# A change to a kernel

A Trainium2 kernel in raw Bass. Each change is traced through the code before it is run; then its result is given, and at the end why.

## The inputs

From the reference program:

~~~python
D_MODEL = 1024
BATCH = 1
SEQ = 256
DEPTH = 4
CHUNK = 64
N_MIXERS = 3
HEAD_DIM = 64
N_HEADS = D_MODEL // HEAD_DIM
D_FF = -(-8 * D_MODEL // (3 * 256)) * 256
RMS_EPS = 1e-6
ROPE_THETA = 10000.0
RW_DECAY_LORA = max(32, int(round(1.8 * D_MODEL ** 0.5 / 32)) * 32)
RW_AAA_LORA = max(32, int(round(1.8 * D_MODEL ** 0.5 / 32)) * 32)
RW_MV_LORA = max(32, int(round(1.3 * D_MODEL ** 0.5 / 32)) * 32)
RW_GATE_LORA = max(32, int(round(0.6 * D_MODEL ** 0.8 / 32)) * 32)
RW_GN_EPS = HEAD_DIM * 1e-5
SB_QBLOCK = 128
DS_TOPK_MAX = 256
DS_IDX_HEADS = 8
DS_IDX_DIM = 64
DS_QBLOCK = CHUNK
DS_IN_WIDTH = 3 * D_MODEL + DS_IDX_HEADS * DS_IDX_DIM + DS_IDX_DIM + DS_IDX_HEADS
N_RWKV = (DEPTH + 2) // 3
N_SB = (DEPTH + 1) // 3
N_DSA = DEPTH // 3
DEPTH_2 = 2
N_HEADS_A = 8
N_HEADS_B = 8
D_A = N_HEADS_A * HEAD_DIM
D_B = N_HEADS_B * HEAD_DIM
D_MIX = D_A + D_B
D_IN = 4 * D_A + 4 * D_B
DILATED_PATTERNS = ((128, 1), (512, 4), (2048, 16))
MOBA_BLOCK = 256
def setup_inputs(seed=0):
    out = dict(first_inputs(seed))
    for name, value in second_inputs(seed + 1).items():
        if name != "x":
            out[name + "_2"] = value
    return out
def setup_inputs(seed=0):
    import zlib
    import numpy as np
    out = dict(_drawn_inputs(seed))
    spreads = {}
    factors = {'norm_mix': 2.905,
     'norm_ffn': 3.805,
     'rw_w1': 8.0,
     'rw_w2': 8.0,
     'rw_a0': 3.064,
     'rw_v0': 8.0,
     'rw_v1': 3.494,
     'rw_v2': 3.455,
     'rw_k_k': 5.496,
     'rw_k_a': 3.096,
     'rw_ln_w': 7.155,
     'rw_ln_b': 6.515,
     'ds_q_norm': 8.0,
     'ds_k_norm': 8.0,
     'pre_norm_gain_2': 3.163,
     'post_norm_gain_2': 19.067,
     'b_ada_2': 3.278}
    for name, (base, spread) in spreads.items():
        noise = np.random.default_rng([zlib.crc32(name.encode()), seed]).standard_normal(out[name].shape)
        drawn = base * np.exp(spread * noise) if base else spread * noise
        out[name] = jnp.asarray(drawn.astype(out[name].dtype))
    for name, factor in factors.items():
        out[name] = (out[name] * factor).astype(out[name].dtype)
    return out
~~~

## The kernel

This version passes the check below. Parts that the changes do not touch are left out, as marked.

~~~python
from contextlib import ExitStack
import numpy as np
import concourse.bass as bass
from concourse import mybir
ALU = mybir.AluOpType
ACT = mybir.ActivationFunctionType
F32 = mybir.dt.float32
F32R = mybir.dt.float32r
I32 = mybir.dt.int32
AX_X = mybir.AxisListType.X
P = 128
D = 1024
S = 256
KD = D // P
FF = 2816
HD = 64
EPS = 1e-6
GN_EPS = HD * 1e-5
NEG = -1e30
GONE = -3e38
RAW = 3
SLOT = 2048
# ... lines 23 to 25 left out
def const_table():
# ... lines 27 to 30 left out
    def add(name, a):
        parts.append((name, np.asarray(a, np.float32)))
# ... lines 33 to 67 left out
    pos = np.arange(S, dtype=np.float32)
    inv = (1.0 / (np.float32(10000.0) ** (np.arange(h, dtype=np.float32) / np.float32(h)))).astype(np.float32)
    ang = (pos[None, :] * inv[i % h][:, None]).astype(np.float32)
# ... lines 71 to 78 stand in the diff
    cnt = ((dl >= 0) & (dl <= 128)) * 1 + ((dl >= 0) & (dl % 4 == 0)) * 1 + ((dl >= 0) & (dl % 16 == 0)) * 1
    dil = np.where(cnt > 0, 8.0 * np.log(np.maximum(cnt, 1)), NEG)
    cau = np.where(dl >= 0, 0.0, NEG)
    vis = np.where(k2 < (q2 // 64 + 1) * 64, 0.0, NEG)
    for name, a in (("dil", dil), ("cau", cau), ("vis", vis)):
        add(name, np.concatenate([a[:P, :P], a[P:, :]], 1))
    off, at = {}, 0
# ... lines 86 to 88 left out
    return np.ascontiguousarray(np.concatenate([a for _, a in parts], 1)), off, kept
class Book:
# ... lines 91 to 94 left out
    def up(self, name, *keys):
        self.n[name] += 1
        for k in keys:
            self.value[name, k] = self.n[name]
        return self.sems[name], 1
    def now(self, name):
        return self.sems[name], self.n[name]
    def mark(self, name, key):
        self.value[name, key] = self.n[name]
    def at(self, name, key):
        return self.sems[name], 1 if self.rehearsal else self.value[name, key]
# ... lines 106 to 108 left out
def build(nc, A, out_ap, OFF, NCONST):
    ctx = ExitStack()
    with ctx:
        def sb(name, shape, dt=F32):
            return ctx.enter_context(nc.sbuf_tensor(name, shape, dt))
        def sem(name):
            return ctx.enter_context(nc.semaphore(name))
        X = sb("X", [P, KD, S])
        raw = sb("raw", [P, RAW, SLOT])
# ... lines 118 to 121 left out
        BUF = {}
        with ExitStack() as over:
            H_, X_ = (over.enter_context(nc.sbuf_tensor(n_, [P, 2, 2048], F32R)) for n_ in ("HH", "XH"))
            E_ = over.enter_context(nc.sbuf_tensor("XE", [P, 2, 14 * 256], F32R))
        HH, HL, XH, XL, XHe, XLe = (t[:, i, :] for t in (H_, X_, E_) for i in range(2))
        for i in (2, 3, 11, 14, 0, 1, 4, 5, 6, 7, 8, 9, 10, 12, 13):
            BUF[i] = sb(f"B{i}", [P, 2048])
        rstd = sb("rstd", [P, S])
        sg = sb("sg", [P, 2, S])
# ... lines 131 to 139 left out
        PS2 = [ctx.enter_context(nc.psum_tensor(f"ps{i}", [P, 2, 512], F32)) for i in range(4)]
        PSB = [PS2[i // 2][:, i % 2, :] for i in range(8)]
        book = Book({n: sem(f"s_{n}") for n in ("unit", "mm", "hi", "act", "lo", "dve", "pool")})
        up, at, mark = book.up, book.at, book.mark
        s_raw = [sem(f"s_raw{i}") for i in range(RAW)]
        s_ada = [sem(f"s_ada{i}") for i in range(3)]
        s_tab, s_const, s_rest, s_x, s_pos, s_out = (sem(f"s_{n}") for n in ("tab", "const", "rest", "x", "pos", "out"))
        s_rows = [sem(f"s_rows{i}") for i in range(3)]
        s_down, s_tail, s_lora_up, s_v2 = (sem(f"s_{n}") for n in ("down", "tail", "lora_up", "v2"))
        def C(name, a=0, b=None):
            o, n = OFF[name]
            return CT[:, o + a:o + (n if b is None else b)]
# ... lines 152 to 157 left out
        def two(ap):
            return ap.rearrange("p (k t) -> p k t", k=2)
# ... lines 160 to 163 left out
        def half(a):
            return slice(64 * a, 64 * a + 64)
# ... lines 166 to 180 left out
        def pair(t, g):
            return FR(t)[:, 2 * g:2 * g + 2, :]
# ... lines 183 to 194 left out
        def whole(kn, n):
            return lambda r: r[:, 0:kn * n].rearrange("p (k n) -> p k n", k=kn)
        plan, first_piece = [], {}
        def plan_w(w, c0, count, kt=KD):
            v = wview(w)
            for g in range(count):
                for k0 in range(0, kt, 8):
                    kn = min(8, kt - k0)
                    c = c0 + g * 256
                    plan.append((True, kn, [(whole(kn, 256), v[:, k0:k0 + kn, c:c + 256])]))
# ... lines 205 to 219 left out
        def plan_hybrid(layer):
# ... lines 221 to 224 left out
            plan_w(A["w_out_2"][layer], 0, 4)
        c4, c5 = 3 * D + 512, 3 * D + 576
        def ki_piece(o, n):
            return lambda r: r[:, 0:136 * KD].rearrange("p (k n) -> p k n", k=KD)[:, :, o:o + n]
        plan_rwkv(0)
        plan_ffn(0)
        first_piece["sb"] = len(plan)
        plan_w(A["sb_w_qkv"][0], 0, 12)
        first_piece["sb out"] = len(plan)
        plan_w(A["sb_w_out"][0], 0, 4)
        plan_ffn(1)
        first_piece["ds"] = len(plan)
        plan_w(A["ds_w_in"][0], 3 * D, 2)
        w_ds = wview(A["ds_w_in"][0])
# ... lines 239 to 258 left out
        cur, bank_of, bank_free = {}, {}, {}
# ... lines 260 to 271 stand in the diff
            for i in (cur["bank"] % 8, cur["bank"] % 8 + 1):
                for ev in bank_free.get(i, ()):
                    e.wait_ge(*at(*ev))
                bank_free[i] = free
# ... lines 276 to 281 left out
        def barrier(e, me, name, others=("mm", "unit", "act", "dve", "pool")):
# ... lines 283 to 301 left out
                e.wait_ge(book.sems["lo"], u + 1)
# ... lines 303 to 318 left out
                e.wait_ge(book.sems["lo"], u + 1)
# ... lines 320 to 333 left out
                e.wait_ge(book.sems["lo"], u + 1)
# ... lines 335 to 352 left out
        def hi(e, count=2):
# ... lines 354 to 357 left out
                    e.wait_ge(book.sems["unit"], u - UNITS + 1)
                e.activation(wh[:, u % UNITS, 0:kn * 256], raw[:, j % RAW, k0 * 256:(k0 + kn) * 256], ACT.Copy).then_inc(*up("hi"))
                cur["hi"] = u + 1
        def lo(e, count=2):
            for u in range(cur["lo"], min(cur["lo"] + count, len(units))):
                j, k0, kn = units[u]
                e.wait_ge(book.sems["hi"], u + 1)
                e.wait_ge(s_raw[j % RAW], landed[j])
                if u >= UNITS:
                    e.wait_ge(book.sems["unit"], u - UNITS + 1)
# ... lines 368 to 406 left out
        rb = rstd[:, :].unsqueeze(1).to_broadcast([P, 2, S])
# ... lines 408 to 418 stand in the diff
        def load_down(e, n):
            for name, a, z in (("rw_w1", 0, 64), ("rw_a1", 64, 128), ("rw_g1", 128, 256)):
                e.dma_start(down[:, :, a:z], wview(A[name][n])[:, :, 0:z - a]).then_inc(s_down, 16)
        def load_tail(e, n):
            e.dma_start(tail[:, :, 0:32], wview(A["rw_g1"][n])[:, :, 128:160]).then_inc(s_tail, 16)
# ... lines 424 to 431 left out
        def sync_program(e):
            e.dma_start(xin, A["x"].rearrange("a (j p) c -> p (a j) c", p=P)).then_inc(s_x, 16)
# ... lines 434 to 443 stand in the diff
                    load_tail(e, 0)
                    e.dma_start(CT[:, FIRST:NCONST], A["const"][:, FIRST:NCONST]).then_inc(s_rest, 16)
                if j == RAW:
                    e.dma_start(v2_up, A["rw_v2"][0]).then_inc(s_v2, 16)
# ... lines 448 to 461 left out
                if j in tables:
                    stage, dst, name, width = tables[j]
                    for engine in ("mm", "unit", "act", "dve", "pool"):
                        e.wait_ge(*at(engine, ("tables", stage)))
                    o = OFF[name][0]
                    e.dma_start(dst, A["const"][:, o:o + width]).then_inc(s_tab, 16)
# ... lines 468 to 478 stand in the diff
                    for i in range(16, 24):
                        if i >= 19:
                            e.wait_ge(*at("mm", ("ada block", i - 3)))
# ... lines 482 to 484 left out
                        e.wait_ge(book.sems["lo"], last_unit[j - RAW] + 1)
# ... lines 486 to 494 left out
        def pe_rms(e, key, sq, tag, fresh=None):
# ... lines 496 to 541 left out
        def pe_ffn(e, layer):
            h = both(H_)
            mark("mm", ("ffn", layer))
            mark("unit", ("ffn", layer))
            for i in range(11):
                wide_block(e, ("g", layer, i), KD, h, [[("dve", ("xl", "o", layer, k // 2))] for k in range(KD)] if i == 0 else None,
                           ("dve", ("g", layer, i)))
# ... lines 549 to 554 stand in the diff
            fm_block(e, ("d", layer, 3), 22, hs, None, ("dve", ("d", layer, 3)))
        def pe_ada(e, t):
            o = bank(e, ("ada", t), ("act", ("ada", t)))
            if t == 0:
# ... lines 559 to 565 stand in the diff
                                 start=k < 4, stop=k >= 4, skip_group_check=True)
                q.then_inc(*up("mm", ("ada block", i), *([("ada", t)] if u else [])))
        def pe_mod(e, t):
            o = bank(e, ("mod", t), ("dve", ("mod", t)))
            e.wait_ge(*at("act", ("ada", t)))
            for m in range(4):
                q = e.matmul(o[:, m:m + 1], ada_rows[:, m * P:m * P + P], C("sel"), start=True, stop=True, skip_group_check=True)
            q.then_inc(*up("mm", ("mod", t)))
# ... lines 574 to 579 left out
        def pe_rwkv(e, layer, n):
# ... lines 581 to 720 left out
            for j in range(2):
                os = [bank(e, ("tp", n, j, a), ("act", ("tp", n, j, a))) for a in range(2)]
# ... lines 723 to 725 left out
                for p_ in range(8):
                    for par in range(2):
                        hd = (2 * p_ + par) * HD
# ... lines 729 to 733 left out
            for g in range(4):
                o = bank(e, ("term", n, g), ("act", ("term", n, g)))
                e.wait_ge(*at("dve", ("term", n, g // 2)))
                e.matmul(o[:, :], C("bones"), term[:, 2 * g:2 * g + 2, :], start=True, stop=True, skip_group_check=True).then_inc(*up("mm", ("term", n, g)))
            jg, g2 = raw_piece(e)
            def gate(g):
                o = bank(e, ("gate", n, g), ("dve", ("term gated", n, g)), ("act", ("gate", n, g)))
# ... lines 741 to 747 stand in the diff
            def own_values(j):
                for par in range(2):
                    o = bank(e, ("u", n, j, par), ("act" if par == 0 else "dve", ("un", n, 2 * j + 1, par)))
                    e.wait_ge(*at("act", ("G", n, j, par)))
                    product(o, j, par, Tt, tile_of(Lk, j, par), True).then_inc(*up("mm", ("u", n, 2 * j, par)))
            def keys_values(j, chunks):
                os = [bank(e, ("s", n, 2 * j + a), ("dve", ("new", n, 2 * j + a))) for a in range(chunks)]
                e.wait_ge(*at("act", ("kTM", n, j, 1)))
                for p_ in range(8):
                    for par in range(2):
                        hd = slice((2 * p_ + par) * HD, (2 * p_ + par) * HD + HD)
# ... lines 759 to 761 left out
            def y_values(j):
                os = [bank(e, ("y", n, 2 * j + a), ("act", ("y", n, 2 * j + a))) for a in range(2)]
                for p_ in range(8):
                    for par in range(2):
                        hd = slice((2 * p_ + par) * HD, (2 * p_ + par) * HD + HD)
# ... lines 767 to 834 left out
            for g in range(4):
                o = bank(e, ("cen", n, g), ("dve", ("cen", n, g)))
                e.wait_ge(*at("act", ("y", n, 3)))
                e.matmul(o[:, :], C("cent"), Y[:, 2 * g:2 * g + 2, :], start=True, stop=True, skip_group_check=True).then_inc(*up("mm", ("cen", n, g)))
            for g in range(4):
                o = bank(e, ("var", n, g), ("act", ("var", n, g)))
# ... lines 841 to 917 stand in the diff
            pT = [BUF[8][:, i * 384:(i + 1) * 384] for i in range(5)]
            def scores(hh):
                rows_, p_ = slice(64 * (hh % 2), 64 * (hh % 2) + 64), hh // 2
                o = bank(e, (L, "qk", hh), ("dve", (L, "lg", hh)))
# ... lines 922 to 930 left out
            def values(p_):
                o = bank(e, (L, "pv", p_), ("act", (L, "pv", p_)))
                for hh in (2 * p_, 2 * p_ + 1):
                    rows_ = slice(64 * (hh % 2), 64 * (hh % 2) + 64)
# ... lines 935 to 980 left out
            def block(name, i):
                fm_block(e, ("ds", name, i), KD, h, None, ("act", ("ds", name, i)))
# ... lines 983 to 1030 left out
            def block(name, g, engine="dve"):
                first = (name, g) == ("q", 0)
                (tm_block if name == "v" else fm_block_8)(e, (L, name, g), h, [[("dve", (L, "hl", k))] for k in range(KD)] if first else None,
                                                          (engine, (L, name, g)))
# ... lines 1035 to 1138 left out
        def log_and_exp(e):
            e.preload_act_table_set("natural_log_exp_and_others")
        def act_rstd(e, key):
            e.wait_ge(*at("mm", key))
            e.activation(rstd[:, :], PSB[bank_of[key]][:, 0:S], ACT.Ln, bias=bias_eps).then_inc(*up("act", (key, "ln")))
            e.wait_ge(*at("act", (key, "ln")))
            e.activation(rstd[:, :], rstd[:, :], ACT.Exp, scale=-0.5).then_inc(*up("act", (key, "rstd")))
# ... lines 1146 to 1188 left out
        def act_ada(e, t):
            e.wait_ge(*at("mm", ("ada", t)))
            if t:
                e.wait_ge(*at("mm", ("mod", t - 1)))
            e.activation(ada_rows, PS("ada", t)[:, :], ACT.Copy).then_inc(*up("act", ("ada", t)))
        def act_ffn(e, layer):
# ... lines 1195 to 1197 left out
            def rest(key, i, dst):
                e.wait_ge(*at("unit", (key, layer, i)))
                e.activation(two(dst), twin((key, layer, i))[1], ACT.Copy).then_inc(*up("act", (key + " rest", layer, i)))
            def rounded(i):
                act_split(e, act_[i % 2], hs(2 * i, 2)[0], ("ac", layer, i), ("hh", layer, i))
            for i in range(11):
# ... lines 1204 to 1211 left out
                    act_modulation_input(e)
# ... lines 1213 to 1218 stand in the diff
                rest("u", i, act_[i % 2])
            rounded(10)
# ... lines 1221 to 1223 left out
        def act_rwkv(e, layer, n):
# ... lines 1225 to 1227 left out
            R_, k_, v_, cum, a_, vmix, kk, sq = FM(4), FM(5), FM(13), FM(7), FM(8), FM(14), FM(9), FM(6)
            def rounded(m, hi_, g, *free):
                for ev in free:
                    e.wait_ge(*at(*ev))
                e.wait_ge(*at("dve", ("xm", n, m, g)))
                e.activation(pair(hi_, g), mix_slot(g), ACT.Copy).then_inc(*up("act", ("xmh", n, m, g)))
# ... lines 1234 to 1402 left out
            for g in range(4):
# ... lines 1404 to 1407 left out
                e.activation(rg, rg, ACT.Exp, scale=-0.5).then_inc(*up("act", ("yrn", n, g)))
            for g in range(4):
                act_split(e, Y[:, 2 * g:2 * g + 2, :], pair(XH, g), ("gated", n, g), ("yh", n, g))
            act_add_x(e, "o", layer, ("norm_ffn", layer))
        def act_stickbreak(e, layer):
# ... lines 1413 to 1449 stand in the diff
            for i in range(16 + 5):
# ... lines 1451 to 1493 left out
            def values(i):
                hi(e)
                e.wait_ge(*at("unit", ("ds", "v", i)))
                e.activation(V[:, :, i * 256:i * 256 + 256], PS("ds", "v", i)[:, :].rearrange("p (j c) -> p j c", j=2), ACT.Copy).then_inc(*up("act", ("ds", "v", i)))
# ... lines 1498 to 1545 left out
            def value_block(g):
                e.wait_ge(*at("unit", (L, "v", g)))
                e.activation(V[:, :, g * 256:g * 256 + 256], PS(L, "v", g)[:, :].rearrange("p (j c) -> p j c", j=2), ACT.Copy).then_inc(*up("act", (L, "v", g)))
            def block(name, g, dst, f=ACT.Copy):
                e.wait_ge(*at("unit", (L, name, g)))
                e.activation(dst[:, 2 * g:2 * g + 2, :], two(PS(L, name, g)[:, :]), f).then_inc(*up("act", (L, name, g)))
# ... lines 1552 to 1641 left out
        def scalar_program(e):
# ... lines 1643 to 1654 left out
            for g in range(4):
                e.wait_ge(*at("mm", ("end", g)))
                e.activation(xo[:, :, g * 256:g * 256 + 256], PS("end", g)[:, :].rearrange("p (j c) -> p j c", j=2),
                             ACT.Copy).then_inc(*up("act", ("end", g)))
        MX, NM, SM, RS = ([small[:, o + 8 * i:o + 2 + 8 * i] for i in range(4)] + [small[:, z:z + 2]]
                          for o, z in ((32, 88), (34, 90), (36, 92), (38, 94)))
        now = book.now
# ... lines 1662 to 1669 stand in the diff
            c_ka = COL["rw_k_a"]
# ... lines 1671 to 1728 left out
        def dve_lo_part(e, x, pair_hl, ev, done):
            hi_, lo_ = pair_hl
            e.wait_ge(*at(*ev))
            e.tensor_tensor(lo_, x, hi_.bitcast(F32), ALU.subtract).then_inc(*up("dve", done))
# ... lines 1733 to 1755 left out
        def dve_ffn(e, layer):
# ... lines 1757 to 1759 left out
            def rest(i):
                dve_lo_part(e, act_[i % 2], hs(2 * i, 2), ("act", ("hh", layer, i)), ("hl", layer, i))
            for i in range(11):
# ... lines 1763 to 1776 left out
                if layer == 2 and i == 8:
# ... lines 1778 to 1783 stand in the diff
                e.wait_ge(*at("act", ("u rest", layer, i)))
                e.tensor_tensor(two(ac), two(ac), twin(("u", layer, i))[0], ALU.add).then_inc(*up("dve", ("u", layer, i)))
# ... lines 1786 to 1791 stand in the diff
            l_, a_ = t // 6, 4 * (t % 6)
            c_b = COL["b_ada_2"] + 4 * t
            e.tensor_tensor(mod[:, l_, a_:a_ + 4], PS("mod", t)[:, 0:4], cols[:, c_b:c_b + 4], ALU.add).then_inc(*up("dve", ("mod", t)))
        def dve_rwkv(e, layer, n):
# ... lines 1796 to 1809 left out
            def prepare(m, hl, *free):
                def rest(g):
                    dve_lo_part(e, mix_slot(g), (pair(hl[0], g), pair(hl[1], g)), ("act", ("xmh", n, m, g)), ("xml", n, m, g))
# ... lines 1813 to 2012 left out
        def dve_out_split(e, layer, O):
            for g in range(4):
                dve_lo_part(e, O[:, 2 * g:2 * g + 2, :], (pair(XH, g), pair(XL, g)), ("act", ("oh", layer, g)), ("ol", layer, g))
        def dve_stickbreak(e, layer):
# ... lines 2017 to 2090 stand in the diff
            for i in range(16 + 5):
                if 0 <= i - 1 < 16:
# ... lines 2093 to 2095 left out
                    e.tensor_tensor(lg[s_], PS(L, "qk", hh)[:, 0:384], bias(hh), ALU.add).then_inc(*up("dve", (L, "lg", hh)))
# ... lines 2097 to 2129 left out
            def rest(k):
                e.wait_ge(*at("act", (L, "hh", k)))
                e.scalar_tensor_tensor(out=FR(HL)[:, k, :], in0=hf[:, k, :], scalar=mod[:, layer, k:k + 1], in1=FR(HH)[:, k, :].bitcast(F32),
                                       op0=ALU.add, op1=ALU.subtract).then_inc(*up("dve", (L, "hl", k)))
# ... lines 2134 to 2227 left out
            def block(name, g, dst, slot):
                o = two(PS(L, name, g)[:, :])
                e.wait_ge(*at("unit", (L, name, g)))
                e.tensor_tensor(FM(12)[:, 2 * slot:2 * slot + 2, :], o, angles(sin2), ALU.mult).then_inc(*up("dve", (L, "sin " + name, g)))
                e.tensor_tensor(dst[:, 2 * g:2 * g + 2, :], o, angles(cos2), ALU.mult).then_inc(*up("dve", (L, name, g)))
# ... lines 2233 to 2245 left out
                    e.tensor_tensor(lg[s_][:, u, :], PS(L, "qk", p, u)[:, 0:384], dil if p < 4 else cau, ALU.add).then_inc(*up("dve", (L, "lg", p, u)))
# ... lines 2247 to 2366 left out
        def pool_rwkv(e, layer, n):
            term, v_ = FM(4), FM(13)
# ... lines 2369 to 2381 left out
            for g in range(4):
# ... lines 2383 to 2385 left out
                e.tensor_tensor(term[:, c, :], v_[:, c, :], term[:, c, :], ALU.mult).then_inc(*up("pool", *([("term", n)] if g == 3 else [])))
            pool_square(e, ("o", layer))
# ... lines 2388 to 2403 stand in the diff
            for k in range(1, KD, 2):
# ... lines 2405 to 2416 left out
        def pool_dsa(e, layer):
# ... lines 2418 to 2420 left out
            q_, k_ = FM(1), FM(4)
# ... lines 2422 to 2441 left out
        def gpsimd_program(e):
# ... lines 2443 to 2449 left out
            pool_ffn(e, 3)
            pool_hybrid(e, 0)
# ... lines 2452 to 2458 stand in the diff
            program(Rehearsal())
        begin(False)
        block = ctx.enter_context(nc.Block())
# ... lines 2462 to 2496 left out
~~~

## The check

Each version is built for the chip and then run in the instruction-level simulator with its race detector on. The run must end, and the outputs must be finite and agree with the reference within bounds. A version can fail by a data race, a semaphore race, a deadlock, NaN or inf, wrong values, a read of memory that it has not written, or a refusal by the build. The simulator fills memory that was never written with NaN and refuses most reads of bytes that still belong to an earlier tile.

## Change 1, to the kernel above

~~~diff
--- before.py
+++ after.py
@@ -71,8 +71,7 @@
     add("cos1", np.cos(ang))
     add("sin1", np.sin(ang))
     strict = (s < t) * 1.0
-    add("sbm", np.concatenate([strict, np.ones((P, P)), strict], 1))
-    add("sbb", np.concatenate([(1 - strict) * NEG, np.zeros((P, P)), (1 - strict) * NEG], 1))
+    add("sbb", np.concatenate([(1 - strict) * NEG, (1 - strict) * NEG], 1))
     q2 = np.arange(S)[:, None]
     k2 = np.arange(S)[None, :]
     dl = q2 - k2
@@ -260,12 +259,19 @@
         def PS(*key):
             return PSB[bank_of[key]]
         def bank(e, key, *free):
-            i = cur["bank"] % 8
+            i = cur["first"] + cur["bank"] % (8 - cur["first"])
             cur["bank"] += 1
             for ev in bank_free.get(i, ()):
                 e.wait_ge(*at(*ev))
             bank_free[i], bank_of[key] = free, i
             return PSB[i]
+        def kept_pair(e, r, key, *free):
+            for i in (2 * r, 2 * r + 1):
+                for ev in bank_free.get(i, ()):
+                    e.wait_ge(*at(*ev))
+                bank_free[i] = free
+            bank_of[key] = 2 * r
+            return PS2[r]
         def bank_pair(e, key, *free):
             if cur["bank"] % 2:
                 cur["bank"] += 1
@@ -408,11 +414,11 @@
         SQ = FM(8)
         edec = float(np.exp(-0.5))
         ident = C("ident")
-        ada_slot = [BUF[2], BUF[11], BUF[14]]
+        ada_slot = [BUF[i] for i in (9, 10, 11, 9, 10, 11, 9, 10, 11, 2, 9, 10, 7, 9, 10, 7, 11, 14, 2, 11, 14, 2, 11, 14)]
         ada_rows = BUF[12][:, 768:1280]
         def ada_load(e, i):
             w = wview(A["w_ada_2"][i // 12])[:, :, (i % 12) * 256:(i % 12) * 256 + 256]
-            e.dma_start(whole(KD, 256)(ada_slot[i % 3]), w).then_inc(s_ada[i % 3], 16)
+            e.dma_start(whole(KD, 256)(ada_slot[i]), w).then_inc(s_ada[i % 3], 16)
         down, down_mixed = (BUF[i][:, :].rearrange("p (k n) -> p k n", k=KD) for i in (9, 10))
         tail, tail_mixed = (BUF[12][:, o:o + 512].rearrange("p (k n) -> p k n", k=KD) for o in (1024, 1536))
         lora_up, v2_up = BUF[6][:, 1024:2048], v2_rows[32:64, :]
@@ -434,10 +440,23 @@
             e.dma_start(CT[:, 0:FIRST], A["const"][:, 0:FIRST]).then_inc(s_const, 16)
             for dst, src in row_loads[0]:
                 e.dma_start(dst, src).then_inc(s_rows[0], 16)
-            tables = {first_piece["sb"] + 3: ("sb", BUF[12][:, 0:768], "sbm", 768),
+            tables = {first_piece["sb"] + 3: ("sb", BUF[12][:, 0:256], "sbb", 256),
                       first_piece["ds"] + 3: ("ds", BUF[9][:, 0:512], "cos1", 512),
                       first_piece["hy", 0] + 3: (("hy", 0), BUF[9][:, 0:768], "dil", 768),
                       first_piece["hy", 1] + 3: (("hy", 1), BUF[9][:, 0:768], "dil", 768)}
+            sb0, ffn1 = first_piece["sb"], first_piece["ffn", 1]
+            ada_at = {sb0 + 4: (0, 1, 2), sb0 + 10: (3, 4), sb0 + 13: (5, 6), sb0 + 15: (7, 8), sb0 + 16: (9, 10, 11),
+                      ffn1 + 5: (12, 13, 14), ffn1 + 12: (15,)}
+            def ada_after(i):
+                if i < 3:
+                    return ("mm", ("sb", 0)), ("unit", ("sb", 0))
+                if i < 9 or i == 15:
+                    return (("mm", ("ada block", i - 3)),)
+                if i == 9:
+                    return (("unit", ("sb", "v", 3)),)
+                if i < 12:
+                    return (("mm", ("ada block", i - 4)),)
+                return (("mm", ("ffn", 1)),)
             for j in range(len(plan)):
                 if j == 1:
                     load_up(e, 0)
@@ -468,11 +487,10 @@
                     if stage == "ds":
                         o = OFF["vis"][0]
                         e.dma_start(BUF[9][:, 512:896], A["const"][:, o:o + 384]).then_inc(s_tab, 16)
-                if j == first_piece["sb out"] + RAW + 1:
-                    e.wait_ge(*at("unit", ("sb", "v", 3)))
-                    for i in range(16):
-                        if i >= 3:
-                            e.wait_ge(*at("mm", ("ada block", i - 3)))
+                if j in ada_at:
+                    for i in ada_at[j]:
+                        for ev in ada_after(i):
+                            e.wait_ge(*at(*ev))
                         ada_load(e, i)
                 if j == first_piece["ds out"] + RAW + 1:
                     e.wait_ge(*at("mm", ("ds", "rope k", 3)))
@@ -549,6 +567,10 @@
                 if i == 0:
                     pe_rms(e, ("rms f", layer), None, ("o", layer))
                 wide_block(e, ("u", layer, i), KD, h, None, ("dve", ("u", layer, i)))
+                if layer == 1 and i in (4, 8):
+                    pe_ada(e, 5 + i // 4)
+                if layer == 1 and i in (6, 10):
+                    pe_mod(e, 5 + i // 4)
             for g in range(3):
                 wide_block(e, ("d", layer, g), 22, both_h, [[("dve", ("hl", layer, k // 2))] for k in range(22)] if g == 0 else None,
                            ("dve", ("d sum", layer, g)))
@@ -559,7 +581,7 @@
                 e.wait_ge(*at("dve", "scb"))
             for u in range(2):
                 i = 2 * t + u
-                w = whole(KD, 256)(ada_slot[i % 3])
+                w = whole(KD, 256)(ada_slot[i])
                 e.wait_ge(s_ada[i % 3], 16 * (i // 3 + 1))
                 for k in range(KD):
                     q = e.matmul(o[32 * (k % 4):32 * (k % 4) + 32, u * 256:u * 256 + 256], scb[:, k, :], w[:, k, :],
@@ -741,7 +763,7 @@
                 for m in range(2):
                     c = (2 * g + m) * P
                     e.matmul(o[:, m * S:(m + 1) * S], g2[:, c:c + P], sg[:, 0, :], start=True, stop=False, skip_group_check=True)
-                    i = e.matmul(o[:, m * S:(m + 1) * S], g2[0:32, D + c:D + c + P], sg[0:32, 1, :], start=False, stop=True, skip_group_check=True)
+                    i = e.matmul(o[:, m * S:(m + 1) * S], g2[:, D + c:D + c + P], sg[:, 1, :], start=False, stop=True, skip_group_check=True)
                 i.then_inc(*up("mm", ("gate", n, g), *([("raw", jg)] if g == 3 else [])))
             def u_bank(c, par):
                 return PS("u", n, c // 2, par)
@@ -841,77 +863,107 @@
                 e.wait_ge(*at("act", ("ysq", n, g)))
                 e.matmul(o[:, :], C("bavg"), sq[:, 2 * g:2 * g + 2, :], start=True, stop=True, skip_group_check=True).then_inc(*up("mm", ("var", n, g)))
             pe_out_proj(e, layer, parts_of(XH, XL), [[("dve", ("yl", n, k // 2))] for k in range(KD)])
+        mask_i, mask_n = XL[:, 1664:1792], XL[:, 1792:2048].rearrange("p (u c) -> p u c", u=2)
+        def sb_pairs(b):
+            return [b[:, r * 768:r * 768 + 768].rearrange("p (u x) -> p u x", u=2) for r in range(2)]
         def pe_stickbreak(e, layer):
             mark("mm", ("sb", 0))
             mark("unit", ("sb", 0))
             mark("mm", ("tables", "sb"))
             mark("unit", ("tables", "sb"))
+            cur["first"] = 4
             q_, k_, V = FM(1), FM(4), TM(5)
             h = parts_of(HH, HL)
-            for i in range(8):
-                fm_block(e, ("sb", "qk", i), KD, h, [[("dve", ("xl", "f", layer - 1, k // 2))] for k in range(KD)] if i == 0 else None,
-                         ("dve", ("sb", "qk", i)))
-                if i == 0:
-                    pe_rms(e, ("rms s", 0), None, ("f", layer - 1))
-            o = bank(e, ("sb", "rt"), ("dve", ("sb", "rt")))
-            e.wait_ge(*at("act", (("rms s", 0), "rstd")))
-            for j in range(2):
-                i = e.transpose(o[:, j * P:j * P + P], rstd[:, j * P:j * P + P], ident)
-            i.then_inc(*up("mm", ("sb", "rt")))
-            for g in range(4):
-                tm_block(e, ("sb", "v", g), h, None, ("dve", ("sb", "v", g)))
-            barrier(e, "mm", ("sb", 1))
-            G = 4
-            sp_, at_ = [BUF[0][:, 0:1536], BUF[9][:, 0:1536]], [BUF[8][:, 0:1536], BUF[3][:, 0:1536]]
-            def s0(g):
-                for p_ in (2 * g, 2 * g + 1):
-                    os = [bank(e, ("sb", "z", hh), ("dve", ("sb", "z", hh))) for hh in (2 * p_, 2 * p_ + 1)]
+            sp_, at_ = sb_pairs(BUF[0]), sb_pairs(BUF[8])
+            def block(name, g):
+                ready = [[("dve", ("xl", "f", layer - 1, k // 2))] for k in range(KD)] if (name, g) == ("q", 0) else None
+                if name == "v":
+                    tm_block(e, ("sb", "v", g), h, None, ("dve", ("sb", "v", g)))
+                else:
+                    fm_block(e, ("sb", name, g), KD, h, ready, ("dve", ("sb", name, g)))
+            def turned_rstd():
+                o = bank(e, ("sb", "rt"), ("dve", ("sb", "rt")))
+                e.wait_ge(*at("act", (("rms s", 0), "rstd")))
+                for j in range(2):
+                    i = e.transpose(o[:, j * P:j * P + P], rstd[:, j * P:j * P + P], ident)
+                i.then_inc(*up("mm", ("sb", "rt")))
+            def scores(g):
+                os = [kept_pair(e, r, ("sb", "z", 2 * g + r), ("act", ("sb", "at", 2 * g + r))) for r in range(2)]
+                e.wait_ge(*at("dve", ("sb", "q", g)))
+                e.wait_ge(*at("dve", ("sb", "k", g)))
+                for r in range(2):
+                    p_ = 2 * g + r
                     for a in range(2):
-                        e.matmul(os[a][:, 0:256], k_[half(a), p_, 0:128], q_[half(a), p_, :], start=True, stop=True, skip_group_check=True)
+                        e.matmul(os[r][:, a, 0:256], k_[half(a), p_, 0:128], q_[half(a), p_, :], start=True, stop=False, skip_group_check=True)
                     for a in range(2):
-                        e.matmul(os[a][:, 256:384], k_[half(a), p_, 128:256], q_[half(a), p_, 128:256], start=True, stop=True,
-                                 skip_group_check=True).then_inc(*up("mm", ("sb", "z", 2 * p_ + a)))
-            def s2(g):
-                for p_ in (2 * g, 2 * g + 1):
-                    os = [bank(e, ("sb", "w", hh), ("dve", ("sb", "w", hh))) for hh in (2 * p_, 2 * p_ + 1)]
+                        e.matmul(os[r][:, a, 256:384], k_[half(a), p_, 128:256], q_[half(a), p_, 128:256], start=False, stop=False, skip_group_check=True)
+                e.wait_ge(*at("act", ("sb", "mask")))
+                for r in range(2):
                     for a in range(2):
-                        e.matmul(os[a][:, 0:256], k_[half(a), p_, 0:128], q_[half(a), p_, :], start=True, stop=False, skip_group_check=True)
+                        i = e.matmul(os[r][:, a, :].rearrange("p (u c) -> p u c", c=P)[:, 0:3:2, :], mask_i, mask_n, start=False, stop=False, skip_group_check=True)
+                    i.then_inc(*up("mm", ("sb", "z", 2 * g + r)))
+            def sums(g):
+                for r in range(2):
+                    p_ = 2 * g + r
+                    o = PS2[r]
+                    e.wait_ge(*at("dve", ("sb", "sp", p_)))
                     for a in range(2):
-                        e.matmul(os[a][:, 256:384], k_[half(a), p_, 128:256], q_[half(a), p_, 128:256], start=False, stop=False, skip_group_check=True)
+                        e.matmul(o[:, a, 0:384], C("ntri"), sp_[r][:, a, :], start=False, stop=False, skip_group_check=True)
                     for a in range(2):
-                        hh = 2 * p_ + a
-                        x = sp_[g % 2][:, (hh % G) * 384:(hh % G) * 384 + 384]
-                        e.wait_ge(*at("pool", ("sb", "sp", hh)))
-                        e.matmul(os[a][:, 0:384], C("ntri"), x, start=False, stop=False, skip_group_check=True)
-                        e.matmul(os[a][:, 128:256], C("nones"), x[:, 256:384], start=False, stop=True,
-                                 skip_group_check=True).then_inc(*up("mm", ("sb", "w", hh)))
-            def s3(g):
-                e.wait_ge(*at("act", ("sb", "at", g)))
-                for m in range(0, G, 2):
-                    p_ = (g * G + m) // 2
+                        i = e.matmul(o[:, a, 128:256], C("nones"), sp_[r][:, a, 256:384], start=False, stop=True, skip_group_check=True)
+                    i.then_inc(*up("mm", ("sb", "w", p_)))
+            def values(g):
+                e.wait_ge(*at("dve", ("sb", "v", g)))
+                for r in range(2):
+                    p_ = 2 * g + r
                     o = bank(e, ("sb", "o", p_), ("dve", ("sb", "o", p_)))
-                    for u in (m, m + 1):
-                        hh = g * G + u
-                        rows_ = slice(64 * (hh % 2), 64 * (hh % 2) + 64)
-                        x = at_[g % 2][:, u * 384:u * 384 + 384]
-                        e.matmul(o[rows_, 0:256], V[:, 0, hh * HD:hh * HD + HD], x[:, 0:256], start=True, stop=False, skip_group_check=True)
-                        i = e.matmul(o[rows_, 128:256], V[:, 1, hh * HD:hh * HD + HD], x[:, 256:384], start=False, stop=True, skip_group_check=True)
+                    e.wait_ge(*at("act", ("sb", "at", p_)))
+                    for a in range(2):
+                        hd = (2 * p_ + a) * HD
+                        e.matmul(o[half(a), 0:256], V[:, 0, hd:hd + HD], at_[r][:, a, 0:256], start=True, stop=False, skip_group_check=True)
+                    for a in range(2):
+                        hd = (2 * p_ + a) * HD
+                        i = e.matmul(o[half(a), 128:256], V[:, 1, hd:hd + HD], at_[r][:, a, 256:384], start=False, stop=True, skip_group_check=True)
                     i.then_inc(*up("mm", ("sb", "o", p_)))
-            s0(0)
-            for g in range(4):
-                if g + 1 < 4:
-                    s0(g + 1)
-                if g:
-                    pe_mod(e, 2 * g - 1)
-                pe_ada(e, 2 * g)
-                s2(g)
-                pe_mod(e, 2 * g)
-                pe_ada(e, 2 * g + 1)
-                if g:
-                    s3(g - 1)
-            s3(3)
-            pe_mod(e, 7)
-            barrier(e, "mm", ("sb", 2))
+            block("q", 0)
+            pe_rms(e, ("rms s", 0), None, ("f", layer - 1))
+            block("k", 0)
+            turned_rstd()
+            block("v", 0)
+            scores(0)
+            block("q", 1)
+            block("k", 1)
+            sums(0)
+            block("v", 1)
+            values(0)
+            scores(1)
+            pe_ada(e, 0)
+            block("q", 2)
+            block("k", 2)
+            sums(1)
+            pe_mod(e, 0)
+            block("v", 2)
+            values(1)
+            scores(2)
+            pe_ada(e, 1)
+            block("q", 3)
+            block("k", 3)
+            sums(2)
+            pe_mod(e, 1)
+            pe_ada(e, 2)
+            block("v", 3)
+            values(2)
+            scores(3)
+            pe_mod(e, 2)
+            pe_ada(e, 3)
+            pe_mod(e, 3)
+            pe_ada(e, 4)
+            sums(3)
+            pe_mod(e, 4)
+            pe_ada(e, 5)
+            values(3)
+            pe_mod(e, 5)
+            cur["first"] = 0
             pe_out_proj(e, layer, parts_of(XH, XL), [[("dve", ("ol", layer, k // 2))] for k in range(KD)])
         def pe_softmax_attn(e, L, q_, k_, V):
             pr = [BUF[7][:, i * 384:(i + 1) * 384] for i in range(5)]
@@ -1213,6 +1265,8 @@
                 rest("g", i, sil[i % 2])
                 e.wait_ge(*at("dve", ("sl", layer, i)))
                 e.activation(sil[i % 2], sil[i % 2], ACT.Silu).then_inc(*up("act", ("silu", layer, i)))
+                if layer == 1 and i in (5, 9):
+                    act_ada(e, 5 + i // 4)
                 hi(e)
                 if i >= 2:
                     e.wait_ge(*at("dve", ("hl", layer, i - 2)))
@@ -1413,37 +1467,60 @@
             barrier(e, "act", ("sb", 0))
             mark("act", ("tables", "sb"))
             O = FM(6)
-            for i in range(8):
-                hi(e)
-                if i == 0:
-                    act_rstd(e, ("rms s", 0))
-            for g in range(4):
-                hi(e)
-            barrier(e, "act", ("sb", 1))
-            ex, at_ = [BUF[7][:, 0:1536], BUF[10][:, 0:1536]], [BUF[8][:, 0:1536], BUF[3][:, 0:1536]]
-            def s0(g):
-                e.wait_ge(*at("dve", ("sb", "z", 4 * g + 3)))
-                e.activation(ex[g % 2], ex[g % 2], ACT.Exp, scale=-1.0).then_inc(*up("act", ("sb", "e", g)))
-            def s1(g):
+            ex, at_ = sb_pairs(BUF[7]), sb_pairs(BUF[8])
+            exw = BUF[7][:, 0:1536]
+            def sizes(g):
+                for r in range(2):
+                    e.wait_ge(*at("mm", ("sb", "z", 2 * g + r)))
+                    i = e.activation(ex[r], PS2[r][:, :, 0:384], ACT.Abs)
+                i.then_inc(*up("act", ("sb", "abs", g)))
+            def exps(g):
+                e.wait_ge(*at("act", ("sb", "abs", g)))
+                e.activation(exw, exw, ACT.Exp, scale=-1.0).then_inc(*up("act", ("sb", "e", g)))
+            def logs(g):
                 e.preload_act_table_set("natural_log")
                 e.wait_ge(*at("act", ("sb", "e", g)))
-                e.activation(ex[g % 2], ex[g % 2], ACT.Ln, bias=1.0).then_inc(*up("act", ("sb", "l", g)))
-            def s2(g):
-                e.wait_ge(*at("dve", ("sb", "w", 4 * g + 3)))
-                e.activation(at_[g % 2], at_[g % 2], ACT.Exp).then_inc(*up("act", ("sb", "at", g)))
-            s0(0)
-            s1(0)
-            for g in range(4):
-                if g + 1 < 4:
-                    s0(g + 1)
-                act_ada(e, 2 * g)
-                s2(g)
-                if g + 1 < 4:
-                    s1(g + 1)
-                act_ada(e, 2 * g + 1)
-            barrier(e, "act", ("sb", 2))
-            for g in range(4):
+                e.activation(exw, exw, ACT.Ln, bias=1.0).then_inc(*up("act", ("sb", "l", g)))
+            def weights(g):
+                log_and_exp(e)
+                for r in range(2):
+                    e.wait_ge(*at("mm", ("sb", "w", 2 * g + r)))
+                    e.activation(at_[r], PS2[r][:, :, 0:384], ACT.Exp).then_inc(*up("act", ("sb", "at", 2 * g + r)))
+            def rounded(g):
+                e.wait_ge(*at("dve", ("sb", "o", 2 * g + 1)))
                 e.activation(pair(XH, g), O[:, 2 * g:2 * g + 2, :], ACT.Copy).then_inc(*up("act", ("oh", layer, g)))
+            hi(e)
+            act_rstd(e, ("rms s", 0))
+            e.wait_ge(s_tab, 16)
+            e.activation(mask_i, ident, ACT.Copy)
+            e.activation(mask_n, BUF[12][:, 0:256].rearrange("p (u c) -> p u c", u=2), ACT.Copy).then_inc(*up("act", ("sb", "mask")))
+            hi(e)
+            hi(e)
+            for g in range(3):
+                hi(e, 1)
+                sizes(g)
+                hi(e, 1)
+                exps(g)
+                if g:
+                    act_ada(e, g - 1)
+                hi(e, 1)
+                logs(g)
+                hi(e, 1)
+                weights(g)
+                hi(e)
+            sizes(3)
+            act_ada(e, 2)
+            exps(3)
+            logs(3)
+            act_ada(e, 3)
+            act_ada(e, 4)
+            weights(3)
+            for g in range(3):
+                if g == 0:
+                    e.wait_ge(*at("mm", ("ada block", 8)))
+                rounded(g)
+            act_ada(e, 5)
+            rounded(3)
             act_add_x(e, "o", layer, ("norm_ffn", layer))
         def act_softmax_attn(e, L, O):
             lg, pr, pT = ([BUF[b][:, i * 384:(i + 1) * 384] for i in range(5)] for b in (0, 7, 8))
@@ -1662,8 +1739,8 @@
         def dve_setup(e):
             least = 2.0 ** 20 * 1e-24
             for o_, v_ in ((bias_eps, EPS), (bias_gn, GN_EPS), (bias10, 10.0 * float(np.log(2.0))), (bias_max, -least), (bias_least, least)):
-                i = e.memset(o_, v_)
-            i.then_inc(*up("dve", "constants"))
+                e.memset(o_, v_)
+            e.memset(sg[:, 1, :], 0.0).then_inc(*up("dve", "constants"))
             for t in range(2):
                 e.wait_ge(*at("mm", ("cols", t)))
                 e.tensor_copy(cols[:, 128 * t:128 * t + n_rows[t]], PS("cols", t)[:, 0:n_rows[t]]).then_inc(*up("dve", ("cols", t)))
@@ -1778,6 +1855,8 @@
                     dve_lora_tail(e, 1)
                 if layer == 0 and i == 6:
                     dve_angles(e)
+                if layer == 1 and i == 8:
+                    dve_mod(e, 6)
                 lo(e)
                 e.wait_ge(*at("act", ("silu", layer, i)))
                 e.tensor_tensor(two(sl), two(sl), rb, ALU.mult).then_inc(*up("dve", ("sr", layer, i)))
@@ -1786,6 +1865,8 @@
                 e.wait_ge(*at("dve", ("u", layer, i)))
                 e.tensor_tensor(ac, sl, ac, ALU.mult).then_inc(*up("dve", ("ac", layer, i)))
             rest(10)
+            if layer == 1:
+                dve_mod(e, 7)
             dve_add_x(e, "f", layer, ("norm_mix", 1) if layer == 0 else None)
         def dve_mod(e, t):
             e.wait_ge(*at("mm", ("mod", t)))
@@ -2017,74 +2098,62 @@
             barrier(e, "dve", ("sb", 0))
             mark("dve", ("tables", "sb"))
             q_, k_, V, O = FM(1), FM(4), TM(5), FM(6)
-            sbb = BUF[12][:, 384:768]
-            for i in range(8):
-                lo(e)
-                if i == 0:
-                    e.wait_ge(*at("act", (("rms s", 0), "rstd")))
-                dst, scale = (q_, 0.125) if i < 4 else (k_, 1.0)
-                g = i % 4
-                e.wait_ge(*at("unit", ("sb", "qk", i)))
-                e.scalar_tensor_tensor(out=dst[:, 2 * g:2 * g + 2, :], in0=two(PS("sb", "qk", i)[:, :]), scalar=scale, in1=rb,
-                                       op0=ALU.mult, op1=ALU.mult).then_inc(*up("dve", ("sb", "qk", i)))
+            ex, sp_ = sb_pairs(BUF[7]), sb_pairs(BUF[0])
             rt = small[:, 96:98]
-            e.wait_ge(*at("mm", ("sb", "rt")))
-            e.tensor_copy(rt.unsqueeze(2), PS("sb", "rt")[:, 0:2 * P].rearrange("p (j c) -> p j c", j=2)[:, :, 0:1]).then_inc(*up("dve", ("sb", "rt")))
-            e.wait_ge(*at("dve", ("sb", "rt")))
-            for g in range(4):
-                lo(e)
+            def block(name, g):
+                dst, scale = (q_, 0.125) if name == "q" else (k_, 1.0)
+                e.wait_ge(*at("unit", ("sb", name, g)))
+                e.scalar_tensor_tensor(out=dst[:, 2 * g:2 * g + 2, :], in0=two(PS("sb", name, g)[:, :]), scalar=scale, in1=rb,
+                                       op0=ALU.mult, op1=ALU.mult).then_inc(*up("dve", ("sb", name, g)))
+            def value_block(g):
                 e.wait_ge(*at("unit", ("sb", "v", g)))
                 o = PS("sb", "v", g)
                 e.tensor_scalar(V[:, 0, g * 256:g * 256 + 256], o[:, 0:S], rt[:, 0:1], None, ALU.mult)
                 e.tensor_scalar(V[:, 1, g * 256:g * 256 + 256], o[:, S:2 * S], rt[:, 1:2], None, ALU.mult).then_inc(*up("dve", ("sb", "v", g)))
-            e.wait_ge(*now("dve"))
-            e.wait_ge(s_tab, 16)
-            barrier(e, "dve", ("sb", 1))
-            G = 4
-            sp_ = [BUF[0][:, 0:1536], BUF[9][:, 0:1536]]
-            ex, at_ = [BUF[7][:, 0:1536], BUF[10][:, 0:1536]], [BUF[8][:, 0:1536], BUF[3][:, 0:1536]]
-            def s0(g):
-                for u in range(G):
-                    hh = g * G + u
-                    c = slice(u * 384, u * 384 + 384)
-                    e.wait_ge(*at("mm", ("sb", "z", hh)))
-                    e.tensor_copy(sp_[g % 2][:, c], PS("sb", "z", hh)[:, 0:384]).then_inc(*up("dve"))
-                    e.wait_ge(*now("dve"))
-                    e.scalar_tensor_tensor(out=ex[g % 2][:, c], in0=sp_[g % 2][:, c], scalar=-1.0, in1=sp_[g % 2][:, c], op0=ALU.mult,
-                                           op1=ALU.max).then_inc(*up("dve", ("sb", "z", hh)))
-            def s1(g):
+            def soft(g):
                 e.wait_ge(*at("act", ("sb", "l", g)))
-                for u in range(G):
-                    c = slice(u * 384, u * 384 + 384)
-                    e.scalar_tensor_tensor(out=sp_[g % 2][:, c], in0=sp_[g % 2][:, c], scalar=0.0, in1=ex[g % 2][:, c], op0=ALU.max,
-                                           op1=ALU.add).then_inc(*up("dve", ("sb", "soft", g * G + u)))
-            def s2(g):
-                for u in range(G):
-                    hh = g * G + u
-                    e.wait_ge(*at("mm", ("sb", "w", hh)))
-                    e.tensor_tensor(at_[g % 2][:, u * 384:u * 384 + 384], PS("sb", "w", hh)[:, 0:384], sbb, ALU.add).then_inc(*up("dve", ("sb", "w", hh)))
-            def s3(g):
+                for r in range(2):
+                    e.scalar_tensor_tensor(out=sp_[r], in0=PS2[r][:, :, 0:384], scalar=0.0, in1=ex[r], op0=ALU.max,
+                                           op1=ALU.add).then_inc(*up("dve", ("sb", "sp", 2 * g + r)))
+            def heads_out(g):
                 for p_ in (2 * g, 2 * g + 1):
                     e.wait_ge(*at("mm", ("sb", "o", p_)))
                     e.tensor_copy(O[:, p_, :], PS("sb", "o", p_)[:, 0:256]).then_inc(*up("dve", ("sb", "o", p_)))
-            s0(0)
-            s1(0)
-            for g in range(4):
-                if g + 1 < 4:
-                    s0(g + 1)
+            def rest(g):
+                dve_lo_part(e, O[:, 2 * g:2 * g + 2, :], (pair(XH, g), pair(XL, g)), ("act", ("oh", layer, g)), ("ol", layer, g))
+            lo(e)
+            e.wait_ge(*at("act", (("rms s", 0), "rstd")))
+            block("q", 0)
+            lo(e)
+            block("k", 0)
+            e.wait_ge(*at("mm", ("sb", "rt")))
+            e.tensor_copy(rt.unsqueeze(2), PS("sb", "rt")[:, 0:2 * P].rearrange("p (j c) -> p j c", j=2)[:, :, 0:1]).then_inc(*up("dve", ("sb", "rt")))
+            lo(e)
+            e.wait_ge(*at("dve", ("sb", "rt")))
+            value_block(0)
+            lo(e)
+            for g in range(3):
+                block("q", g + 1)
+                lo(e, 1)
+                soft(g)
+                lo(e, 1)
+                block("k", g + 1)
+                lo(e)
                 if g:
-                    dve_mod(e, 2 * g - 1)
-                s2(g)
-                if g + 1 < 4:
-                    s1(g + 1)
-                dve_mod(e, 2 * g)
-                if g:
-                    s3(g - 1)
-            s3(3)
-            dve_mod(e, 7)
-            e.wait_ge(*now("dve"))
-            barrier(e, "dve", ("sb", 2))
-            dve_out_split(e, layer, O)
+                    dve_mod(e, g - 1)
+                value_block(g + 1)
+                heads_out(g)
+                if g < 2:
+                    lo(e)
+            dve_mod(e, 2)
+            soft(3)
+            dve_mod(e, 3)
+            dve_mod(e, 4)
+            for g in range(3):
+                rest(g)
+            heads_out(3)
+            rest(3)
+            dve_mod(e, 5)
             dve_add_x(e, "o", layer, ("norm_ffn", layer))
         def dve_softmax_attn(e, L, bias):
             lg, pr = ([BUF[b][:, i * 384:(i + 1) * 384] for i in range(5)] for b in (0, 7))
@@ -2388,16 +2457,6 @@
         def pool_stickbreak(e, layer):
             barrier(e, "pool", ("sb", 0))
             mark("pool", ("tables", "sb"))
-            e.wait_ge(s_tab, 16)
-            barrier(e, "pool", ("sb", 1))
-            sbm = BUF[12][:, 0:384]
-            sp_ = [BUF[0][:, 0:1536], BUF[9][:, 0:1536]]
-            for g in range(4):
-                for u in range(4):
-                    x = sp_[g % 2][:, u * 384:u * 384 + 384]
-                    e.wait_ge(*at("dve", ("sb", "soft", 4 * g + u)))
-                    e.tensor_tensor(x, x, sbm, ALU.mult).then_inc(*up("pool", ("sb", "sp", 4 * g + u)))
-            barrier(e, "pool", ("sb", 2))
             pool_square(e, ("o", layer))
         def pool_lo_parts(e):
             hf = FM(0)
@@ -2452,7 +2511,7 @@
             pool_hybrid(e, 1)
         def begin(rehearsal):
             book.begin(rehearsal)
-            cur.update(bank=0, unit=0, raw=0, hi=0, lo=0, rope=0)
+            cur.update(bank=0, first=0, unit=0, raw=0, hi=0, lo=0, rope=0)
             bank_free.clear()
         begin(True)
         for program in (tensor_program, scalar_program, vector_program, gpsimd_program):
~~~

### Trace

1. Hunks in order.
- const_table: `sbm` dropped, `sbb` shrunk to 256 columns.
- `bank`: rotates from `cur["first"]`; new `kept_pair` uses PS2[0] and PS2[1], banks 0 to 3.
- `ada_slot`: 24 entries over BUF 2, 7, 9, 10, 11, 14; semaphores still `s_ada[i % 3]`.
- sync program: table is 256 columns of `sbb`; `ada_at` and `ada_after` place ada loads 0 to 15.
- `pe_ffn`, `act_ffn`, `dve_ffn`: ada 6 and 7 move into FFN 1.
- gate matmul: 128 rows of `g2` and `sg`, with `sg[:, 1, :]` zeroed in `dve_setup`.
- stickbreak on PE, ACT, DVE and Pool: projections interleaved q, k, v per group; mask added by matmul; scores stay in PSUM; barriers 1 and 2 go.
- `begin`: adds `first=0`.

2. Banks. With first=4, `bank` gives 4 + counter % 4, so banks 4..7. The kept pairs are 0..3. After stickbreak first=0, and `bank_free` still carries the old waits for every bank. `bank_pair`, whose index is `cur["bank"] % 8`, is not used by the printed stickbreak calls. Closed.

3. Accumulation in a kept bank. For each a, the first matmul has start=True on columns 0:256. The next, start=False on 256:384, finds cleared bits and overwrites, as the Trainium skill's PSUM page says for the bank's zero region. The mask view `[:, 0:3:2, :]` is columns 0:128 and 256:384, both written, so it adds. The two halves use row tiles 0 and 64 but banks a=0 and a=1, so two row tiles do not share a bank. `ntri` then `nones` add to the same group. Closed.

4. Mask arithmetic. Identity times `(1 - strict) * NEG` puts about -1e30 on the masked entries. Abs gives 1e30, Exp with scale -1 gives 0, Ln(1+0)=0, and max(z,0)+0=0, so the old multiply by `sbm` is reproduced. The final Exp gives 0. No inf arises. Closed.

5. Can `mask_i`, `mask_n` in XL columns 1664:2048 be overwritten early? Their writer waits through `barrier(e, "act", ("sb", 0))` and `s_tab`; readers wait on `("sb", "mask")`. The overwriters are `rounded(3)` in XH, not XL, and `rest(3)`, which follows `heads_out(3)`, whose mm wait is later than scores(3). `rest(2)` covers columns 1024:1536 only. Closed.

6. Reuse of ex, sp_ and at_ for g=1. `sizes(1)` waits mm z 2; PE issued those after `kept_pair` waited act `at` 0 and 1. That `at` waited mm w, and w waited dve `sp`, so `soft(0)` has finished with ex and PSUM. `soft(1)` follows act l 1, hence sums(0). `weights(1)` waits mm w 2, issued after values(0) on PE, and matmuls complete in program order by the Trainium skill's tensor engine page. At g=3 values(2) precedes sums(3). Closed.

7. Gate rows 32:128. `sg[:, 1, :]` is zeroed by the memset carrying `"constants"`. The `g2` rows beneath must be finite: whole pieces of 8*256=2048 columns write all 128 partitions of a slot, but which piece preceded `g2` there stands in left-out lines, as does the `sg` writer. Not settled by the print.

8. Ada loads on one semaphore. Load 6 goes to `s_ada[0]` at sb0+13; its reader waits for 16*(6//3+1)=48. Load 9 uses the same semaphore and waits only for `("unit", ("sb", "v", 3))`. PE issues v 3 before `pe_ada(e, 3)`, which holds block 6. So load 9 may be issued while load 6 is unconsumed, even unlanded. Likewise load 10 waits block 6 while the earlier user of `s_ada[1]` is load 7, and load 11 waits block 7 while `s_ada[2]` serves load 8. The Trainium skill's DMA page warns that two DMAs in flight on one semaphore can fill each other's count. This is a possible semaphore race, realised only if the older load is still outstanding when the newer one completes partly. Loads 12 to 14 wait `("mm", ("ffn", 1))`, after blocks 0..11, and 15 waits block 12: closed.

9. Ada deadlock question. Load 9 is queued at j = sb0+16, past the 12 qkv pieces (sb0..sb0+11) and four out pieces (sb0+12..sb0+15). The blocks its neighbours 10 and 11 need, 6 and 7, use loads 6 and 7, already issued. No cycle.

10. Which weights does each projection take? The plan is `plan_w(A["sb_w_qkv"][0], 0, 12)`. `plan_w` runs g=0..11 with `c = c0 + g * 256`, k0=0, kn=8, so one piece each: piece 0 columns 0:256, piece 1 columns 256:512, piece 4 columns 1024:1280, piece 8 columns 2048:2304. The removed DVE code used blocks 0..3 as q, 4..7 as k, then v 0..3, so the matrix is q, k, v in 1024-column parts.

11. The new PE calls are q0, k0, v0, q1, k1, v1, q2, k2, v2, q3, k3, v3. Do they select a piece by name? The calls are `fm_block(e, ("sb", name, g), KD, h, ready, ("dve", ("sb", name, g)))` and `tm_block(e, ("sb", "v", g), h, None, ...)`, carrying no column or piece number; the old calls carried none either. `hi` and `lo` walk `units` sequentially with `raw[:, j % RAW, ...]`, and a unit slot is refilled only after unit u - UNITS. The weights are thus a stream, consumed in plan order.

12. By hand: q0 takes piece 0, correct. k0 takes piece 1, columns 256:512, which are q group 1. v0 takes piece 2, q group 2. q1 takes piece 3, q group 3. k1 takes piece 4, k group 0. v1 takes piece 5, k group 1. The last, v3, takes piece 11, v group 3, correct. Ten of twelve blocks hold foreign columns or the wrong heads. No hunk alters the plan around `first_piece["sb"]`, so nothing closes this.

13. Effect: the counts agree (12 pieces, 12 blocks), so nothing hangs, and all numbers stay finite. Keys and values of heads 0..3 are query projections; the attention output differs wholly from the reference, enters X through `pe_out_proj`, and reaches the output.

14. Weighing. The piece order fault is certain on every schedule. The shared `s_ada` counts of step 8 are possible and depend on load timing; the `g2` rows of step 7 are unsettled. The forecast is finite but wrong values, with a semaphore race as the runner-up.

Verdict before the run: it gives wrong values (chance of passing: 4 in 100).

### Result

The version failed with a semaphore race.

~~~text
SemaphoreRace: SP (I-24999) increments semaphore 111:s_ada1 from 48 to 64 and is not ordered after PE (I-5320)'s wait for it >= 48, which can be met by SP (I-24991) (incremented it to 48) and also by this update: on hardware the wait may pass after either.
~~~

## Trying a fix

Step 8 names it: 48 to 64 on s_ada1 is load 10, behind block 6; the wait for 48 is block 7. Load 11 slips likewise; each of the three gets block i - 3. The plan edit mends steps 10 to 12, a separate fault awaiting this one.

~~~diff
--- before.py
+++ after.py
@@ -229,5 +229,7 @@
         plan_ffn(0)
         first_piece["sb"] = len(plan)
-        plan_w(A["sb_w_qkv"][0], 0, 12)
+        for group in range(4):
+            for part in range(3):
+                plan_w(A["sb_w_qkv"][0], part * D + group * 256, 1)
         first_piece["sb out"] = len(plan)
         plan_w(A["sb_w_out"][0], 0, 4)
@@ -454,7 +456,7 @@
                     return (("mm", ("ada block", i - 3)),)
                 if i == 9:
-                    return (("unit", ("sb", "v", 3)),)
+                    return (("unit", ("sb", "v", 3)), ("mm", ("ada block", 6)))
                 if i < 12:
-                    return (("mm", ("ada block", i - 4)),)
+                    return (("mm", ("ada block", i - 3)),)
                 return (("mm", ("ffn", 1)),)
             for j in range(len(plan)):
~~~

Loads 9, 10 and 11 now follow the waits of blocks 6, 7 and 8. Block 8 needs loads 8 and earlier, and no `hi` or `lo` call stands between blocks 7 and 8, so no cycle appears. The plan still holds twelve pieces, now in the order q, k, v per group. The remaining risks are the `g2` rows of step 7, buffer reuse in FFN 1 and lines not printed. Chance of passing: 70 in 100.

The patched version passed the check.

The run confirms that the three edits together pass (not on a chip); none was run alone. The added orders cure the reported race. Block i - 3 is enough but not the only order that would do: for the count, an order after the increments of load i - 3 would serve too. Loads 10 and 11 give up starting as soon as their own buffers are free: each now waits one block more. The orders for loads 9 and 11 rest on the print alone, since the message names only load 10. The plan edit follows from steps 10 to 12, which infer from the calls how the left-out bodies of `fm_block` and `tm_block` take their pieces; no run showed the wrong values they predict.

## Why change 1 failed

The deciding rule is the simulator's: an increment that a `>=` wait did not count is safe when it is ordered after that wait, or after the increments that the wait counted; load 10's is ordered after neither. Before the change one period of three governed buffers, semaphores and waits alike, so waiting for block i - 3 freed both at once. The change gave loads 10 and 11 a buffer last used by load i - 4, and took the wait from the buffer alone.

A chip could be harmed (not run). The Trainium skill's DMA page says two DMAs in flight on one semaphore can fill each other's count. If load 7 is late, parts of load 10 can let block 7 read stale bytes of `BUF[10]`.

The second fault has its own rule: a stream of weights without names is consumed in plan order, so a reordered set of calls needs a reordered plan.

The trace in hindsight. Step 14 went wrong. Step 8 had already found the missing order, but step 14 called it "possible and depend on load timing" and ranked it below wrong values. The check lists a semaphore race as its own failure, and it goes by order, not by which load happened to land late. Step 8 has the same fault where it says the race is "realised only if the older load is still outstanding": that limits harm on a chip, not the check. The wait `i - 4` against a rotation of 3 showed that before the run. Wrong values would need a finished run and a comparison at the end.

Steps 10 to 13 describe a second fault that the code supports. The failing run stopped at the race and never reported it, and the patched version reorders the plan. Step 8's case on `s_ada[2]` follows from the same printed lines but is not named by the message. Step 7's `g2` rows are unchanged in the patched version, which passed.

To carry over. When DMA loads rotate over n semaphores and a change alters what load i waits for, as with a wait for block i - m with m larger than n, check whether load i is ordered after the consumer's wait for load i - n, or after the increments which that wait counted. If it is ordered after neither, rank the race above value faults, because the detector needs no bad timing.
